# A change to a kernel

A Trainium2 kernel in Tile for eight cores. Each change is traced through the code before it is run; then its result is given, and at the end why.

## The inputs

From the reference program:

~~~python
D_MODEL = 1024
BATCH = 1
SEQ = 1024
DEPTH = 1
D_MIX = D_MODEL
D_CONV = D_MIX // 2
CONV_GROUPS = 8
D_GLA = D_MIX - D_CONV
GLA_HEADS = 4
HEAD_V = D_GLA // GLA_HEADS
HEAD_K = HEAD_V // 2
D_GLA_K = GLA_HEADS * HEAD_K
GATE_RANK = 16
GATE_NORMALIZER = 16.0
CHUNK = 64
D_FF = 2816
CONV_WIDTH = 3
EPS = 1e-6
SPLIT_SIZES = (D_CONV, D_CONV, D_CONV,
               D_GLA_K, D_GLA_K, D_GLA, D_GLA,
               GATE_RANK, GATE_RANK)
D_IN = sum(SPLIT_SIZES)
kernel_name = "hybrid_shortconv_gla_convffn_encoder"
_drawn_inputs = setup_float32
def setup_float32(seed: int = 0) -> dict:
    key = jax.random.key(0)
    ks = jax.random.split(key, 20)
    f32 = jnp.float32
    nrm = lambda k, shape, scale: jax.random.normal(k, shape, f32) * scale
    gain = lambda k, shape: 1.0 + 0.05 * jax.random.normal(k, shape, f32)
    return {
        "x": jax.random.normal(ks[0], (BATCH, SEQ, D_MODEL), f32),
        "norm_mix_pre": gain(ks[1], (DEPTH, D_MODEL)),
        "norm_mix_post": gain(ks[2], (DEPTH, D_MODEL)),
        "norm_ffn_pre": gain(ks[3], (DEPTH, D_MODEL)),
        "norm_ffn_post": gain(ks[4], (DEPTH, D_MODEL)),
        "w_in": nrm(ks[5], (DEPTH, D_MODEL, D_IN), D_MODEL ** -0.5),
        "conv_a": nrm(ks[6], (DEPTH, CONV_WIDTH, D_CONV), CONV_WIDTH ** -0.5),
        "gate_up_fwd": nrm(ks[7], (DEPTH, GATE_RANK, D_GLA_K), GATE_RANK ** -0.5),
        "gate_bias_fwd": nrm(ks[8], (DEPTH, D_GLA_K), 0.1),
        "gate_up_bwd": nrm(ks[9], (DEPTH, GATE_RANK, D_GLA_K), GATE_RANK ** -0.5),
        "gate_bias_bwd": nrm(ks[10], (DEPTH, D_GLA_K), 0.1),
        "gla_head_norm": gain(ks[11], (DEPTH, HEAD_V)),
        "w_out": nrm(ks[12], (DEPTH, D_MIX, D_MODEL), D_MIX ** -0.5),
        "w_up": nrm(ks[13], (DEPTH, D_MODEL, 2 * D_FF), D_MODEL ** -0.5),
        "conv_ffn": nrm(ks[14], (DEPTH, CONV_WIDTH, 2 * D_FF), CONV_WIDTH ** -0.5),
        "w_down": nrm(ks[15], (DEPTH, D_FF, D_MODEL), D_FF ** -0.5),
    }
def setup_float32(seed=0):
    import zlib
    import numpy as np
    out = dict(_drawn_inputs(seed))
    spreads = {}
    factors = {'gate_bias_fwd': 4.621, 'gate_bias_bwd': 4.306}
    for name, (base, spread) in spreads.items():
        noise = np.random.default_rng([zlib.crc32(name.encode()), seed]).standard_normal(out[name].shape)
        drawn = base * np.exp(spread * noise) if base else spread * noise
        out[name] = jnp.asarray(drawn.astype(out[name].dtype))
    for name, factor in factors.items():
        out[name] = (out[name] * factor).astype(out[name].dtype)
    return out
def setup_inputs():
    return {k: jnp.asarray(v).astype(jnp.bfloat16) for k, v in setup_float32(0).items()}
~~~

## The kernel

This version passes the check below.

~~~python
import math
import concourse.bass as bass
from concourse import mybir
from concourse.libnrt import (
    TRN2_NUM_CORES_PER_NODE,
    PhysicalAddress,
    get_dma_mask_from_physical,
    logical_to_physical_core_id,
)
from concourse.kernels.custom_comms.operand import DstId, remote_transfer
BF = mybir.dt.bfloat16
F32 = mybir.dt.float32
ACT = mybir.ActivationFunctionType
OP = mybir.AluOpType
ET = mybir.EngineType
P = 128
T = 1024
D = 1024
KT = 8
DFF = 2816
HF = DFF // 2
NF = HF // P
EPS = 1e-6
OWN = 130
OWX = 132
def input_shard_spec():
    return {
        "gate_up_fwd": (None, None, ("core_a", "core_b")),
        "gate_up_bwd": (None, None, ("core_a", "core_b")),
        "gate_bias_fwd": (None, ("core_a", "core_b")),
        "gate_bias_bwd": (None, ("core_a", "core_b")),
    }
class Peers:
    def __init__(self, arm):
        self.r = arm.logical % 8
        self.base = arm.logical - self.r
        self.par = arm.node_id_4 & 1
        self.me = arm.pa.phys
    def phys(self, r):
        return logical_to_physical_core_id(self.base + r, self.par, trn_type="TRN2")
    def mask(self, r):
        return get_dma_mask_from_physical(self.me, self.phys(r))
    def mask_from(self, a, b):
        return get_dma_mask_from_physical(self.phys(a), self.phys(b))
    def send(self, r, mask, sem, src, dst):
        pa = PhysicalAddress.from_phys(self.phys(r))
        return remote_transfer(
            dst_ids=[DstId(rid=pa.rid, pnc=pa.pnc)],
            dma_engine_mask=mask,
            remote_sem=sem.sem,
            src=src,
            dst=dst,
        )
    def spread(self, n=2):
        taken, masks = 0, {}
        order = sorted(range(8), key=lambda d: bin(self.mask(d)).count("1"))
        for d in order:
            free = self.mask(d) & ~taken
            mine = [e for e in range(16) if free >> e & 1][:n]
            assert len(mine) == n
            masks[d] = sum(1 << e for e in mine)
            taken |= masks[d]
        return masks
def kernel(tc, ins, outs):
    nc = tc.nc
    x = ins["x"][0]
    w_in = ins["w_in"][0]
    w_out = ins["w_out"][0]
    w_up = ins["w_up"][0]
    w_down = ins["w_down"][0]
    out = outs[0][0]
    groups = [list(range(8))]
    pid = nc.partition_id()
    head = pid // 2
    u = pid % 2
    import contextlib
    with contextlib.ExitStack() as st:
        st.enter_context(nc.allow_low_precision("bf16 operands"))
        st.enter_context(nc.allow_non_contiguous_dma("weight column slices"))
        const = st.enter_context(tc.sbuf_pool(name="const", bufs=1))
        wts = st.enter_context(tc.sbuf_pool(name="wts", bufs=1))
        act = st.enter_context(tc.sbuf_pool(name="act", bufs=1))
        work = st.enter_context(tc.sbuf_pool(name="work", bufs=2))
        psum = st.enter_context(tc.psum_pool(name="ps", bufs=8))
        def ps(shape, dt=F32):
            return psum.tile(shape, dt, tag="ps", name="ps")
        mst = contextlib.ExitStack()
        mix = mst.enter_context(tc.sbuf_pool(name="mix", bufs=1))
        def after(inst, other):
            tc.add_manual_dep(
                inst.ins, other.ins.name,
                mybir.DependencyInfo(mybir.DependencyClass.Sync, mybir.DependencyReason.DATA),
                reason="bounded prefetch",
            )
        xts = [mix.tile([P, D], BF, tag="xt", bufs=8, name="xt") for _ in range(8)]
        xw = act.tile([P, D], BF, name="xw")
        prowA = const.tile([10, P], BF, name="prowA")
        wr = mix.tile([P, KT, 224], BF, tag="wr", name="wr")
        w_in_k = w_in.rearrange("(k p) c -> p k c", p=P)
        for i in range(8):
            nc.sync.dma_start(out=xts[i][:], in_=x[i * P:(i + 1) * P, :])
            if i == 0:
                nc.sync.dma_start(out=prowA[0:8, :], in_=ins["norm_mix_pre"][0].rearrange("(k p) -> k p", p=P))
            if i == 1:
                nc.sync.dma_start(out=wr[:, :, 0:64], in_=w_in_k[:, :, bass.ds(pid * 64 + 2048, 64)])
                nc.sync.dma_start(out=wr[:, :, 64:96], in_=w_in_k[:, :, 3072:3104])
        nc.sync.dma_start(out=wr[:, :, 160:224], in_=w_in_k[:, :, bass.ds(head * 64 + 1792, 64)])
        nc.sync.dma_start(out=wr[:, :, 96:160], in_=w_in_k[:, :, bass.ds(head * 64 + 1536, 64)])
        nc.sync.dma_start(out=xw[:], in_=x[bass.ds(pid * P, P), :])
        nc.scalar.preload_act_table_set("natural_log_exp_and_others")
        warm = mix.tile([P, D], BF, tag="junk", bufs=1, name="junk")
        nc.vector.memset(warm[:], 0.0)
        wps = ps([P, 512])
        for _ in range(4):
            nc.tensor.matmul(wps[:], warm[:, 0:P], warm[:, 0:512], start=True, stop=True)
        ident = const.tile([P, P], BF, name="ident")
        nc.gpsimd.memset(ident[:], 1.0)
        nc.gpsimd.affine_select(
            out=ident[:], in_=ident[:], pattern=[[1, P]], compare_op=OP.is_equal,
            fill=0.0, base=0, channel_multiplier=-1,
        )
        prow = const.tile([102, P], BF, name="prow")
        gup = const.tile([32, P], BF, name="gup")
        nc.gpsimd.memset(gup[:], 0.0)
        gp = nc.gpsimd
        gp.dma_start(out=prowA[8:9, 0:64], in_=ins["gate_bias_fwd"][0:1, :])
        gp.dma_start(out=prowA[8:9, 64:128], in_=ins["gate_bias_bwd"][0:1, :])
        gp.dma_start(out=gup[0:16, 0:64], in_=ins["gate_up_fwd"][0])
        gp.dma_start(out=gup[16:32, 64:128], in_=ins["gate_up_bwd"][0])
        gp.dma_start(out=prowA[9:10, :], in_=ins["gla_head_norm"][0:1, :])
        w2 = wts.tile([P, KT, 2048], BF, tag="wbig", name="w2")
        cf = ins["conv_ffn"][0]
        rows = [
            (66, 78, ins["conv_a"][0].rearrange("t (k p) -> (t k) p", p=P)),
            (78, 86, ins["norm_mix_post"][0].rearrange("(k p) -> k p", p=P)),
            (86, 94, ins["norm_ffn_pre"][0].rearrange("(k p) -> k p", p=P)),
            (94, 102, ins["norm_ffn_post"][0].rearrange("(k p) -> k p", p=P)),
        ]
        for t in range(3):
            rows.append((11 * t, 11 + 11 * t, cf[t, bass.ds(u * HF, HF)].rearrange("(k p) -> k p", p=P)))
            rows.append((33 + 11 * t, 44 + 11 * t, cf[t, bass.ds(u * HF + DFF, HF)].rearrange("(k p) -> k p", p=P)))
        for c0, s0 in ((1536, 2560), (1792, 2816), (0, 512), (512, 1024), (1024, 0), (256, 768), (768, 1280), (1280, 256)):
            nc.sync.dma_start(out=w2[:, :, c0:c0 + 256], in_=w_in_k[:, :, s0:s0 + 256])
            for a, b, src in rows[:2]:
                nc.sync.dma_start(out=prow[a:b, :], in_=src)
            rows = rows[2:]
        dgp = const.tile([P, KT, P], BF, name="dgp")
        wo = wts.tile([P, KT, D], BF, tag="wmid", name="wo")
        wo_v = w_out.rearrange("(k p) c -> p k c", p=P)
        pieces = []
        for k2 in range(8):
            pieces.append(nc.sync.dma_start(out=wo[:, k2:k2 + 1, :], in_=wo_v[:, k2:k2 + 1, :]))
        wug = wts.tile([P, KT, HF], BF, name="wug")
        wuv = wts.tile([P, KT, HF], BF, name="wuv")
        w_up_k = w_up.rearrange("(k p) c -> p k c", p=P)
        def bounded(inst, n=3):
            after(inst, pieces[-n])
            pieces.append(inst)
        held = []
        for c0 in range(0, HF, 256):
            n = min(256, HF - c0)
            for wt, o0 in ((wug, 0), (wuv, DFF)):
                d_ = nc.sync.dma_start(out=wt[:, :, c0:c0 + n], in_=w_up_k[:, :, bass.ds(u * HF + (o0 + c0), n)])
                bounded(d_)
                if len(pieces) == 9:
                    held.append(d_)
        ones_d = const.tile([P, P], BF, name="ones_d")
        nc.vector.memset(ones_d[:], 1.0 / D)
        ones_e = const.tile([P, P], BF, name="ones_e")
        nc.vector.memset(ones_e[:], 1.0 / P)
        sgn = const.tile([P, 2], F32, name="sgn")
        nc.vector.memset(sgn[0:64, 0:1], 1.0 / 16)
        nc.vector.memset(sgn[64:128, 0:1], -1.0 / 16)
        nc.vector.memset(sgn[0:64, 1:2], -1.0 / 16)
        nc.vector.memset(sgn[64:128, 1:2], 1.0 / 16)
        epsc = const.tile([P, 1], F32, name="epsc")
        nc.vector.memset(epsc[:], EPS)
        mhalf = const.tile([P, 2], F32, name="mhalf")
        nc.vector.memset(mhalf[:], -0.5)
        lnq = const.tile([P, 1], F32, name="lnq")
        nc.vector.memset(lnq[:], math.log(0.125))
        g_pre_t = const.tile([P, 8], F32, name="g_pre_t")
        g_pre = g_pre_t[:]
        pB = const.tile([P, 2], F32, name="pB")
        bias = pB[:, 0:1]
        hnorm = pB[:, 1:2]
        def gpre():
            ptp = ps([P, 8], BF)
            nc.tensor.transpose(ptp[:], prowA[0:8, :], ident[0:8, 0:8])
            nc.vector.tensor_copy(g_pre_t[:], ptp[:])
        def biases():
            ptb = ps([P, 10], BF)
            nc.tensor.transpose(ptb[:], prowA[:], ident[0:10, 0:10])
            nc.vector.tensor_copy(pB[:], ptb[:, 8:10])
        def rsqrt(dst, src, eps, tmp=None):
            t_ = dst if tmp is None else tmp
            nc.scalar.activation(t_, src, ACT.Ln, bias=epsc[:] if eps else 0.0)
            nc.scalar.activation(dst, t_, ACT.Exp, scale=-0.5)
        o_got = act.tile([P, 4, OWN], BF, name="o_got")
        h2 = act.tile([P, KT, OWN], BF, name="h2")
        g_got = act.tile([P, NF, P], BF, name="g_got")
        cst = st.enter_context(contextlib.ExitStack())
        cc = cst.enter_context(
            tc.collective(replica_groups=groups, shared_outs=[o_got[:], h2[:], g_got[:]], sems=3)
        )
        s_o, s_h, s_g = cc.sems
        def arms():
            return tc.SwitchCoreId([ET.Pool], n=TRN2_NUM_CORES_PER_NODE)
        wa = wts.tile([P, KT, 224], BF, name="wa")
        def wv():
            nc.vector.tensor_tensor(
                wa[:, :, 0:96], wr[:, :, 0:96], g_pre.unsqueeze(2).broadcast_to([P, KT, 96]), OP.mult)
        def wqk():
            nc.gpsimd.tensor_tensor(
                wa[:, :, 96:224], wr[:, :, 96:224], g_pre.unsqueeze(2).broadcast_to([P, KT, 128]), OP.mult)
        dup = const.tile([P, 2, 2, 64], BF, name="dup")
        for a in range(2):
            nc.gpsimd.tensor_copy(dup[:, a, :, :], ident[:, 64 * a:64 * a + 64].unsqueeze(1).broadcast_to([P, 2, 64]))
        xT = act.tile([P, KT, T + 4], BF, tag="xT", name="xT")
        nc.vector.memset(xT[:, :, 0:2], 0.0)
        nc.vector.memset(xT[:, :, T + 2:T + 4], 0.0)
        ms = const.tile([P, 9], F32, name="ms")
        rs = const.tile([P, 9], F32, name="rs")
        rs2 = const.tile([P, 8], F32, name="rs2")
        vtok = mix.tile([P, 8, 64], BF, name="vtok")
        lrT = mix.tile([32, T + 1], BF, name="lrT")
        nc.vector.memset(lrT[:, 0:1], 0.0)
        X = mix.tile([P, T], F32, name="X")
        Xc = X[:].rearrange("p (c t) -> p c t", t=P)
        q_in = mix.tile([P, T], BF, name="q_in")
        k_in = mix.tile([P, T], BF, name="k_in")
        ktok = mix.tile([P, 8, P], BF, name="ktok")
        lnx = const.tile([P, 9], F32, name="lnx")
        qk = [None] * 4
        lrps = [None] * 2
        vls = [None] * 8
        grs = [None] * 8
        lrts = [None] * 8
        def stats(i, eng=nc.scalar):
            src = xts[i] if i < 8 else xw
            vec = eng is nc.vector
            junk = mix.tile([P, D], BF, tag="junkv" if vec and i < 8 else "junk", bufs=1, name="junk")
            if vec:
                nc.vector.scalar_tensor_tensor(junk[:], src[:], 1.0 / D, src[:], OP.mult, OP.mult, accum_out=ms[:, i:i + 1])
            else:
                nc.scalar.activation(junk[:], src[:], ACT.Square, scale=1.0 / 32, accum_out=ms[:, i:i + 1])
        def roots(i, n=1):
            rsqrt(rs[:, i:i + n], ms[:, i:i + n], EPS, tmp=lnx[:, i:i + n])
        def rootp(i):
            nc.gpsimd.tensor_scalar(lnx[:, i:i + 2], ms[:, i:i + 2], EPS, 0.0, OP.add, OP.add)
            nc.gpsimd.tensor_tensor(rs[:, i:i + 2], lnx[:, i:i + 2], mhalf[:], OP.pow)
        def root2(i):
            nc.gpsimd.tensor_tensor(rs2[:, i:i + 2], rs[:, i:i + 2], rs[:, i:i + 2], OP.mult)
        def transp(i):
            xt = xts[i]
            tp = ps([P, KT, P], BF)
            for k in range(KT):
                nc.tensor.transpose(tp[:, k, :], xt[:, k * P:(k + 1) * P], ident[:])
            nc.vector.tensor_copy(xT[:, :, 2 + i * P:2 + (i + 1) * P], tp[:])
        def vlm(i):
            if i % 2 == 0:
                vt_ = ps([P, 192 + P])
                vls[i] = vls[i + 1] = vt_[:, 0:192].rearrange("p (a c) -> p a c", a=2)
                grs[i] = grs[i + 1] = vt_[:, 192:192 + P]
            vl = vls[i][:, i % 2, :]
            for k in range(KT):
                nc.tensor.matmul(vl, xT[:, k, 2 + i * P:2 + (i + 1) * P], wa[:, k, 0:96], start=k == 0, stop=k == KT - 1)
        def gram(i):
            for k in range(KT):
                xc = xT[:, k, 2 + i * P:2 + (i + 1) * P]
                nc.tensor.matmul(grs[i], xc, xc, start=k == 0, stop=k == KT - 1)
        def gdiag(i):
            gd = mix.tile([P, P], BF, tag="gd", bufs=2, name="gd")
            nc.vector.scalar_tensor_tensor(gd[:], grs[i], 1.0 / D, ident[:], OP.mult, OP.mult, accum_out=ms[:, i:i + 1])
        def lrt_(i):
            lrt = mix.tile([P, 32], BF, tag="lrt", bufs=3, name="lrt")
            nc.scalar.activation(lrt[:], vls[i][:, i % 2, 64:96], ACT.Copy, scale=rs[:, i:i + 1])
            lrts[i] = lrt
        def vt(i):
            nc.vector.tensor_tensor(
                vtok[:, i:i + 2, :], vls[i][:, :, 0:64], rs2[:, i:i + 2].unsqueeze(2).broadcast_to([P, 2, 64]), OP.mult)
        def lrm(i):
            hf = i // 4
            if i % 4 == 0:
                lrps[hf] = ps([32, 512], BF)
            nc.tensor.transpose(lrps[hf][:, (i % 4) * P:(i % 4 + 1) * P], lrts[i][:], ident[:])
            if i % 4 == 3:
                nc.scalar.copy(lrT[:, 1 + hf * 512:1 + (hf + 1) * 512], lrps[hf][:])
        kqp, kqs = [None] * 2, [None] * 2
        def kqm(hf, k0, k1):
            if k0 == 0:
                kqp[hf] = ps([P, 512])
            for k in range(k0, k1):
                nc.tensor.matmul(
                    kqp[hf][:], wa[:, k, 96:224],
                    xT[:, k, 2 + hf * 512:2 + (hf + 1) * 512], start=k == 0, stop=k == KT - 1)
        def kqc(hf):
            kqs[hf] = mix.tile([P, 512], BF, tag="kqs", bufs=2, name="kqs")
            nc.scalar.copy(kqs[hf][:], kqp[hf][:])
        def kqd(hf):
            for a in (1, 0):
                qk[2 * hf + a] = ps([P, 512])
                nc.tensor.matmul(qk[2 * hf + a][:], dup[:, a, :, :].rearrange("p d f -> p (d f)"), kqs[hf][:], start=True, stop=True)
        pres = [None] * 2
        eqk = [None] * 2
        def prem(hf):
            pre = ps([P, 512])
            nc.tensor.matmul(pre[0:64, :], gup[:, 0:64], lrT[:, 1 + hf * 512:513 + hf * 512], start=True, stop=True)
            nc.tensor.matmul(pre[64:128, :], gup[:, 64:128], lrT[:, hf * 512:512 + hf * 512], start=True, stop=True)
            pres[hf] = pre
        abs_, mns = [None] * 2, [None] * 2
        def gate_abs(hf):
            ab = mix.tile([P, 512], F32, tag="ab", bufs=2, name="ab")
            nc.scalar.activation(ab[:], pres[hf][:], ACT.Abs, bias=bias)
            abs_[hf] = ab
        def gate_ex(hf):
            nc.scalar.activation(abs_[hf][:], abs_[hf][:], ACT.Exp, scale=-1.0)
        def gate_ln(hf):
            nc.scalar.activation(abs_[hf][:], abs_[hf][:], ACT.Ln, bias=1.0)
        def gate_min(hf):
            mn = mix.tile([P, 512], F32, tag="mn", bufs=2, name="mn")
            nc.vector.tensor_scalar(mn[:], pres[hf][:], bias, 0.0, OP.add, OP.min)
            mns[hf] = mn
        def gate_scan(hf):
            sl = slice(hf * 512, (hf + 1) * 512)
            mn = mns[hf]
            nc.vector.tensor_tensor_scan(
                X[:, sl], mn[:], abs_[hf][:], 0.0 if hf == 0 else X[:, 511:512], OP.add, OP.subtract)
        def gate_dd(hf):
            dd = mns[hf][:].rearrange("p (c t) -> p c t", t=P)
            nc.vector.tensor_tensor(
                dd, Xc[:, 4 * hf:4 * hf + 4, :],
                Xc[:, 4 * hf:4 * hf + 4, 64:65].broadcast_to([P, 4, P]), OP.subtract,
            )
        eks, eqs = [None] * 2, [None] * 2
        def gate_ek(hf):
            eks[hf] = mix.tile([P, 512], BF, tag="ee", bufs=4, name="ek")
            nc.scalar.activation(eks[hf][:], mns[hf][:], ACT.Exp, scale=sgn[:, 1:2])
        def gate_eq(hf):
            eqs[hf] = mix.tile([P, 512], BF, tag="ee", bufs=4, name="eq")
            nc.scalar.activation(eqs[hf][:], mns[hf][:], ACT.Exp, scale=sgn[:, 0:1], bias=lnq[:])
        def kscaled(hf):
            sl = slice(hf * 512, (hf + 1) * 512)
            nc.vector.tensor_tensor(k_in[:, sl], qk[2 * hf + 1][:], eks[hf][:], OP.mult)
        def qscaled(hf):
            sl = slice(hf * 512, (hf + 1) * 512)
            nc.vector.tensor_tensor(q_in[:, sl], qk[2 * hf][:], eqs[hf][:], OP.mult)
        def ktm(hf):
            kt = ps([P, 4, P], BF)
            for c in range(4):
                nc.tensor.transpose(kt[:, c, :], k_in[:, (4 * hf + c) * P:(4 * hf + c + 1) * P], ident[:])
            nc.scalar.copy(ktok[:, 4 * hf:4 * hf + 4, :], kt[:])
        am = mix.tile([P, 2, 8, P], BF, tag="wr", name="am")
        scs = {}
        def scm(hf, d):
            sc = ps([P, 4, P])
            for c in range(4):
                cs = slice((4 * hf + c) * P, (4 * hf + c + 1) * P)
                nc.tensor.matmul(sc[:, c, :], k_in[64 * d:64 * d + 64, cs], q_in[64 * d:64 * d + 64, cs], start=True, stop=True)
            scs[hf, d] = sc
        def amc(hf, d):
            dst = am[:, d, 4 * hf:4 * hf + 4, :]
            if d == 0 or hf == 0:
                nc.scalar.copy(dst, scs[hf, d][:])
            else:
                nc.vector.tensor_copy(dst, scs[hf, d][:])
            sg = 1 if d == 0 else -1
            nc.gpsimd.affine_select(
                out=dst, in_=dst, pattern=[[0, 4], [sg, P]], compare_op=OP.is_ge,
                fill=0.0, base=0, channel_multiplier=-sg,
            )
        hO = act.tile([P, KT, OWX], BF, name="hO")
        xo = act.tile([P, KT, OWX], BF, name="xo")
        ms0 = const.tile([P, OWN], F32, name="ms0")
        emr = const.tile([P, OWN], BF, name="emr")
        rown = const.tile([P, OWX], F32, name="rown")
        def own_x():
            nc.gpsimd.tensor_copy(xo[:], xT[:, :, bass.ds(pid * P, OWX)])
            sq = mix.tile([P, KT, OWX], BF, tag="junk", bufs=1, name="junk")
            nc.vector.tensor_tensor(sq[:], xo[:], xo[:], OP.mult)
            nc.gpsimd.tensor_tensor(hO[:], xo[:], g_pre.unsqueeze(2).broadcast_to([P, KT, OWX]), OP.mult)
            return sq
        def own_ms(sq):
            msp = ps([P, OWX])
            for k in range(KT):
                nc.tensor.matmul(msp[:], ones_d[:], sq[:, k, :], start=k == 0, stop=k == KT - 1)
            return msp
        def own_ln(msp):
            nc.scalar.activation(rown[:], msp[:], ACT.Ln, bias=epsc[:])
        def own_exp(msp):
            nc.scalar.activation(rown[:], rown[:], ACT.Exp, scale=-0.5)
        def own_m(msp):
            nc.scalar.activation(ms0[:], msp[:, 1:131], ACT.Identity, bias=epsc[:])
        def own_scale():
            nc.gpsimd.tensor_tensor(hO[:], hO[:], rown[:].unsqueeze(1).broadcast_to([P, KT, OWX]), OP.mult)
        arg = const.tile([P, 2, 8], F32, name="arg")
        fac = const.tile([P, 2, 8], F32, name="fac")
        dec = const.tile([P, 8], F32, name="dec")
        kvs = mix.tile([P, 8, 64], F32, tag="ab", bufs=2, name="ab")
        sp = mix.tile([P, 8, 64], BF, name="sp")
        osb = mix.tile([P, 8, OWN], BF, tag="junkv", bufs=1, name="junk")[0:64, :, :]
        def args():
            nc.gpsimd.tensor_tensor(arg[0:64, 0, 1:8], Xc[0:64, 1:8, 64], Xc[0:64, 0:7, 127], OP.subtract)
            nc.gpsimd.tensor_tensor(arg[64:128, 0, 0:7], Xc[64:128, 0:7, 64], Xc[64:128, 1:8, 0], OP.subtract)
            nc.gpsimd.tensor_tensor(arg[0:64, 1, :], Xc[0:64, :, 127], Xc[0:64, :, 64], OP.subtract)
            nc.gpsimd.tensor_tensor(arg[64:128, 1, ::-1], Xc[64:128, :, 0], Xc[64:128, :, 64], OP.subtract)
        def facs():
            nc.scalar.activation(fac[:], arg[:], ACT.Exp, scale=sgn[:, 0:1])
        def decs():
            nc.gpsimd.tensor_tensor(dec[0:64, :], fac[0:64, 0, :], fac[0:64, 1, :], OP.mult)
            nc.gpsimd.tensor_tensor(dec[64:128, :], fac[64:128, 0, ::-1], fac[64:128, 1, :], OP.mult)
        kvh = []
        def kvm(hf):
            if hf == 0:
                kvh.append(ps([P, 8, 64]))
            kv = kvh[0]
            for c in range(4 * hf, 4 * hf + 4):
                nc.tensor.matmul(kv[0:64, c, :], ktok[:, c, 0:64], vtok[:, c, :], start=True, stop=True)
                nc.tensor.matmul(kv[64:128, 7 - c, :], ktok[:, c, 64:128], vtok[:, c, :], start=True, stop=True)
        def states(fills):
            kv = kvh[0]
            nc.vector.tensor_tensor(kvs[:], kv[:], fac[:, 1, :].unsqueeze(2).broadcast_to([P, 8, 64]), OP.mult)
            for n in range(1, 7):
                nc.vector.scalar_tensor_tensor(kvs[:, n, :], kvs[:, n - 1, :], dec[:, n:n + 1], kvs[:, n, :], OP.mult, OP.add)
                if n < 5:
                    spc(n - 1)
                fills[n]()
            nc.vector.tensor_tensor(
                sp[0:64, 5:8, :], kvs[0:64, 4:7, :], fac[0:64, 0, 5:8].unsqueeze(2).broadcast_to([64, 3, 64]), OP.mult)
            nc.vector.tensor_tensor(
                sp[64:128, 0:3, :], kvs[64:128, 6:3:-1, :], fac[64:128, 0, 0:3].unsqueeze(2).broadcast_to([64, 3, 64]), OP.mult)
        def spc(n):
            nc.scalar.mul(sp[0:64, n + 1, :], kvs[0:64, n, :], fac[0:64, 0, n + 1:n + 2])
            nc.scalar.mul(sp[64:128, 6 - n, :], kvs[64:128, n, :], fac[64:128, 0, 6 - n:7 - n])
        ops_ = [None] * 2
        def om(hf):
            op = ps([64, 4, P])
            for c in range(4):
                cc_ = 4 * hf + c
                nc.tensor.matmul(op[:, c, :], vtok[:, cc_, :], am[:, 0, cc_, :], start=c == 0, stop=False, skip_group_check=True)
                nc.tensor.matmul(op[:, c, :], vtok[:, cc_, :], am[:, 1, cc_, :], start=False, stop=False, skip_group_check=True)
            ops_[hf] = op
        def oi(hf):
            op = ops_[hf]
            for c in range(4):
                cc_ = 4 * hf + c
                cs = slice(cc_ * P, (cc_ + 1) * P)
                nc.tensor.matmul(op[:, c, :], sp[:, cc_, :], q_in[:, cs], start=False, stop=True, skip_group_check=True)
        def oc(hf):
            op = ops_[hf]
            if hf == 0:
                cp = nc.scalar.copy
                cp(osb[0:64, 0:4, 1:129], op[:])
                cp(osb[0:64, 1:5, 0], op[:, :, 127])
                return cp(osb[0:64, 0:3, 129], op[:, 1:4, 0])
            cp = nc.vector.tensor_copy
            cp(osb[0:64, 4:8, 1:129], op[:])
            cp(osb[0:64, 5:8, 0], op[:, 0:3, 127])
            return cp(osb[0:64, 3:7, 129], op[:, :, 0])
        yT = act.tile([P, KT, OWN], BF, name="yT")
        cv = act.tile([P, 4, 3, OWX], BF, name="cv")
        mcv = act.tile([P, 4, OWX], BF, name="mcv")
        dg = act.tile([P, 3, 4, P], BF, name="dg")
        sgo = act.tile([P, 4, OWN], BF, name="sgo")
        pT = const.tile([P, 102], F32, name="pT")
        pgs = [None] * 2
        egs = [None] * 2
        def params():
            ptp2 = ps([P, 102], BF)
            nc.tensor.transpose(ptp2[:], prow[:], ident[0:102, 0:102])
            nc.vector.tensor_copy(pT[:], ptp2[:])
        def convm(j):
            pj = ps([P, 3, OWX])
            for a in range(3):
                c0 = 512 * a + j * P
                for k in range(KT):
                    nc.tensor.matmul(pj[:, a, :], w2[:, k, c0:c0 + P], hO[:, k, :], start=k == 0, stop=k == KT - 1)
            nc.scalar.copy(cv[:, j, :, :], pj[:])
            nc.gpsimd.tensor_tensor(mcv[:, j, :], cv[:, j, 0, :], cv[:, j, 1, :], OP.mult)
        def diag(j, n):
            for t in range(3):
                nc.gpsimd.tensor_tensor(
                    dg[:, t, j:j + n, :], ident[:].unsqueeze(1).broadcast_to([P, n, P]),
                    pT[:, 66 + 4 * t + j:66 + 4 * t + j + n].unsqueeze(2).broadcast_to([P, n, P]), OP.mult)
        def convt(j, n):
            yp = ps([P, n, OWN])
            for jj in range(n):
                for t in range(3):
                    nc.tensor.matmul(yp[:, jj, :], dg[:, t, j + jj, :], mcv[:, j + jj, t:t + OWN], start=t == 0, stop=t == 2)
            nc.vector.tensor_tensor(yT[:, j:j + n, :], yp[:], cv[:, j:j + n, 2, 1:131], OP.mult)
        def gom(j2):
            pg = ps([P, 2, OWN])
            for jj in range(2):
                c0 = 1536 + (2 * j2 + jj) * P
                for k in range(KT):
                    nc.tensor.matmul(pg[:, jj, :], w2[:, k, c0:c0 + P], hO[:, k, 1:131], start=k == 0, stop=k == KT - 1)
            pgs[j2] = pg
        def goa(j2):
            eg = work.tile([P, 2, OWN], F32, tag="eg", bufs=2, name="eg")
            nc.scalar.activation(eg[:], pgs[j2][:], ACT.Abs)
            nc.scalar.activation(eg[:], eg[:], ACT.Exp, scale=-1.0)
            nc.scalar.activation(eg[:], eg[:], ACT.Ln, bias=1.0)
            egs[j2] = eg
        def gob(j2):
            eg, pg = egs[j2], pgs[j2]
            nc.vector.scalar_tensor_tensor(eg[:], pg[:], 0.0, eg[:], OP.min, OP.subtract)
            nc.scalar.activation(eg[:], eg[:], ACT.Exp)
        def goc(j2):
            nc.vector.scalar_tensor_tensor(sgo[:, 2 * j2:2 * j2 + 2, :], egs[j2][:], hnorm, pgs[j2][:], OP.mult, OP.mult)
        def warmup(n):
            wt_ = ps([P, 512])
            for _ in range(n):
                nc.tensor.matmul(wt_[:], ident[:], w2[:, 0, 0:512], start=True, stop=True)
        V, A = nc.vector, nc.scalar
        with tc.manual_schedule(engines={ET.PE, ET.Activation, ET.DVE, ET.Pool}):
            nc.gpsimd.memset(arg[:], 0.0)
            nc.gpsimd.memset(sp[:], 0.0)
            nc.gpsimd.memset(osb[0:64, 0, 0:1], 0.0)
            nc.gpsimd.memset(osb[0:64, 7, OWN - 1:OWN], 0.0)
            transp(0)
            gpre()
            stats(0)
            transp(1)
            stats(1)
            rootp(0)
            root2(0)
            wv()
            transp(2)
            stats(2)
            vlm(0)
            vlm(1)
            lrt_(0)
            lrt_(1)
            transp(3)
            vlm(2)
            lrm(0)
            lrm(1)
            stats(4)
            transp(4)
            vlm(3)
            gram(3)
            gdiag(3)
            stats(6)
            rootp(2)
            root2(2)
            wqk()
            vt(0)
            transp(5)
            vlm(4)
            stats(7)
            lrt_(2)
            lrt_(3)
            transp(6)
            vlm(5)
            gram(5)
            gdiag(5)
            vt(2)
            lrm(2)
            lrm(3)
            roots(4, 2)
            transp(7)
            vlm(6)
            biases()
            prem(0)
            lrt_(4)
            lrt_(5)
            kqm(0, 0, 2)
            roots(6, 2)
            vlm(7)
            root2(4)
            sq = own_x()
            root2(6)
            lrm(4)
            lrm(5)
            gate_abs(0)
            kqm(0, 2, 4)
            lrt_(6)
            lrt_(7)
            gate_ex(0)
            gate_min(0)
            lrm(6)
            lrm(7)
            msp = own_ms(sq)
            gate_ln(0)
            gate_scan(0)
            prem(1)
            gate_abs(1)
            own_ln(msp)
            kqm(0, 4, 8)
            gate_ex(1)
            own_exp(msp)
            own_scale()
            kqm(1, 0, 8)
            gate_ln(1)
            own_m(msp)
            gate_min(1)
            gate_dd(0)
            gate_scan(1)
            kqc(0)
            gate_ek(0)
            kqc(1)
            gate_eq(0)
            kqd(0)
            kqd(1)
            gate_dd(1)
            args()
            gate_ek(1)
            gate_eq(1)
            facs()
            decs()
            nc.gpsimd.tensor_scalar(emr[:], ms0[:], EPS, 0.0, OP.mult, OP.add)
            kscaled(0)
            vt(4)
            kscaled(1)
            qscaled(0)
            vt(6)
            qscaled(1)
            gom(0)
            ktm(0)
            params()
            ktm(1)
            scm(0, 0)
            scm(0, 1)
            diag(0, 2)
            kvm(0)
            kvm(1)
            amc(0, 0)
            amc(0, 1)
            scm(1, 0)
            scm(1, 1)
            gom(1)
            g_post, g_ffn = pT[:, 78:86], pT[:, 86:94]
            ones_x = const.tile([P, KT, P], BF, name="ones_x")
            ones_z = const.tile([P, KT, P], BF, name="ones_z")
            gpf = const.tile([P, KT], F32, name="gpf")
            xog = act.tile([P, KT, OWN], BF, name="xog")
            side = []
            for m in range(KT):
                side.append((ones_x[:, m, :], ones_d[:], g_post[:, m:m + 1], 2.0))
                side.append((ones_z[:, m, :], ones_d[:], g_post[:, m:m + 1], g_post[:, m:m + 1]))
            def fill(n, eng=nc.vector):
                for _ in range(min(n, len(side))):
                    dst, src, a, b = side.pop(0)
                    eng.tensor_scalar(dst, src, a, b, OP.mult, OP.mult)
            def xogp(a, b):
                for m in range(a, b):
                    nc.gpsimd.tensor_scalar(xog[:, m, :], xo[:, m, 1:131], g_ffn[:, m:m + 1], 0.0, OP.mult, OP.add)
            nop = lambda: None
            states({1: lambda: amc(1, 0), 2: lambda: amc(1, 1), 3: nop, 4: nop, 5: nop, 6: nop})
            fill(8)
            nc.gpsimd.tensor_tensor(gpf[:], g_post, g_ffn, OP.mult)
            convm(0)
            om(0)
            om(1)
            goa(0)
            oi(0)
            oi(1)
            oc(0)
            oc_last = oc(1)
            after(held[0], oc_last)
            diag(2, 2)
            for arm in arms():
                pe = Peers(arm)
                masks = pe.spread()
                hh, uu = pe.r // 2, pe.r % 2
                cc.remote_dma_fused([
                    pe.send(d, masks[d], s_o, osb[0:64, d, :], o_got[64 * uu:64 * uu + 64, hh, :]) for d in range(8)
                ])
            goa(1)
            gob(0)
            gob(1)
            convm(1)
            goc(0)
            goc(1)
            xogp(0, 4)
            convm(2)
            convt(0, 2)
            convm(3)
            zps = [ps([P, 3, OWN]) for _ in range(3)]
            grp = ((0, 3), (3, 3), (6, 2))
            def zm(g, ks):
                g0, gn = grp[g]
                for m in range(gn):
                    for k in ks:
                        nc.tensor.matmul(
                            zps[g][:, m, :], wo[:, k, (g0 + m) * P:(g0 + m + 1) * P], yT[:, k, :],
                            start=m == 0 and k == 0, stop=k == KT - 1, skip_group_check=True)
            cc.wait_inc(s_o, 16, acquire=[o_got[:]])
            osq = act.tile([P, 4, OWN], BF, name="osq")
            og = act.tile([P, 4, OWN], BF, name="og")
            rh = act.tile([P, 4, OWN], BF, name="rh")
            osq_i = nc.vector.tensor_tensor(osq[:], o_got[:], o_got[:], OP.mult)
            pms = []
            for j2 in range(2):
                pm = ps([P, 2, OWN])
                for jj in range(2):
                    nc.tensor.matmul(pm[:, jj, :], ones_e[:], osq[:, 2 * j2 + jj, :], start=True, stop=False)
                    nc.tensor.matmul(pm[:, jj, :], ones_e[:], emr[:], start=False, stop=True)
                pms.append(pm)
            nc.vector.tensor_tensor(og[:], o_got[:], sgo[:], OP.mult)
            for j2 in range(2):
                lt = work.tile([P, 2, OWN], F32, tag="eg", bufs=2, name="eg")
                rsqrt(rh[:, 2 * j2:2 * j2 + 2, :], pms[j2][:], 0.0, tmp=lt[:])
            for g in range(3):
                zm(g, (0, 1))
            convt(2, 1)
            convt(3, 1)
            for k in (2, 3):
                for g in range(3):
                    zm(g, (k,))
            for j2 in range(2):
                nc.vector.tensor_tensor(
                    yT[:, 4 + 2 * j2:6 + 2 * j2, :], og[:, 2 * j2:2 * j2 + 2, :], rh[:, 2 * j2:2 * j2 + 2, :], OP.mult)
            xogp(4, KT)
            fill(8)
        mst.close()
        ffn = st.enter_context(tc.sbuf_pool(name="ffn", bufs=1, reuse_waits="tile"))
        zg = ffn.tile([P, KT, OWN], BF, name="zg")
        zf = ffn.tile([P, KT, OWN], BF, name="zf")
        zq = ffn.tile([P, KT, OWN], BF, name="zq")
        zb = ffn.tile([P, KT, OWN], BF, name="zb")
        xz = ffn.tile([P, NF * P], BF, tag="gb", name="gb")[:, 0:KT * OWN].rearrange("p (k t) -> p k t", k=KT)
        with tc.manual_schedule(engines={ET.PE, ET.Activation, ET.DVE, ET.Pool}):
            s1, s2, s3 = ps([P, OWN]), ps([P, OWN]), ps([P, OWN])
            sums = {1: (s1, zq, lambda m: ones_d[:]), 2: (s2, xz, lambda m: ones_x[:, m, :]), 3: (s3, zq, lambda m: ones_z[:, m, :])}
            def sm(a, g):
                dst, src, w_ = sums[a]
                g0, gn = grp[g]
                for m in range(g0, g0 + gn):
                    nc.tensor.matmul(dst[:], w_(m), src[:, m, :], start=m == 0, stop=m == KT - 1)
            for g, (g0, gn) in enumerate(grp):
                zm(g, (4, 5, 6, 7))
                gs = slice(g0, g0 + gn)
                if g == 2:
                    nc.scalar.activation(zq[:, gs, :], zps[g][:, 0:gn, :], ACT.Square)
                nc.scalar.copy(zb[:, gs, :], zps[g][:, 0:gn, :])
                if g < 2:
                    nc.vector.tensor_tensor(zq[:, gs, :], zb[:, gs, :], zb[:, gs, :], OP.mult)
                nc.vector.tensor_tensor(xz[:, gs, :], zb[:, gs, :], xo[:, gs, 1:131], OP.mult)
                nc.gpsimd.tensor_tensor(zf[:, gs, :], zb[:, gs, :], gpf[:, gs].unsqueeze(2).broadcast_to([P, gn, OWN]), OP.mult)
            for a, g in ((1, 0), (3, 0), (2, 0), (1, 1), (3, 1), (1, 2), (3, 2), (2, 1), (2, 2)):
                sm(a, g)
            dz = const.tile([P, OWN], F32, name="dz")
            dzb = const.tile([P, OWN], BF, name="dzb")
            lnz = const.tile([P, OWN], F32, name="lnz")
            rzb = const.tile([P, OWN], BF, name="rzb")
            s0 = const.tile([P, OWN], F32, name="s0")
            nc.scalar.activation(lnz[:], s1[:], ACT.Ln, bias=epsc[:])
            nc.scalar.activation(dz[:], lnz[:], ACT.Exp, scale=0.5)
            nc.scalar.activation(dzb[:], lnz[:], ACT.Exp, scale=0.5)
            nc.vector.scalar_tensor_tensor(s0[:], s1[:], EPS, ms0[:], OP.add, OP.mult)
            nc.vector.tensor_tensor(s0[:], s0[:], s3[:], OP.add)
            s4 = const.tile([P, OWN], F32, name="s4")
            xs = ffn.tile([P, NF * P], BF, tag="ga", name="ga")[:, 0:KT * OWN].rearrange("p (k t) -> p k t", k=KT)
            def zstep(eng, a, b, add):
                if add:
                    eng.tensor_tensor(zf[:, a:b, :], zf[:, a:b, :], xs[:, a:b, :], OP.add)
                else:
                    eng.tensor_tensor(xs[:, a:b, :], xog[:, a:b, :], dzb[:].unsqueeze(1).broadcast_to([P, b - a, OWN]), OP.mult)
            zstep(nc.gpsimd, 0, 2, False)
            zstep(nc.gpsimd, 0, 2, True)
            nc.vector.tensor_tensor(s4[:], s2[:], dz[:], OP.mult)
            zstep(nc.vector, 2, 5, False)
            nc.vector.tensor_tensor(s0[:], s0[:], s4[:], OP.add)
            rx = const.tile([P, OWN], BF, name="rx")
            lnr = const.tile([P, OWN], F32, name="lnr")
            rsqrt(rx[:], s0[:], 0.0, tmp=lnr[:])
            nc.scalar.activation(rzb[:], lnz[:], ACT.Exp, scale=-0.5)
            warmup(6)
            zstep(nc.vector, 5, 8, False)
            zstep(nc.vector, 2, 5, True)
            zstep(nc.vector, 5, 8, True)
            h2o = ffn.tile([P, KT, OWN], BF, name="h2o")
            for a in range(2):
                ks = slice(4 * a, 4 * a + 4)
                h2_last = nc.vector.tensor_tensor(h2o[:, ks, :], zf[:, ks, :], rx[:].unsqueeze(1).broadcast_to([P, 4, OWN]), OP.mult)
            for g0, gn in grp:
                zp = zps[g0 // 3]
                for m in range(gn):
                    zg_last = nc.scalar.mul(zg[:, g0 + m, :], zb[:, g0 + m, :], g_post[:, g0 + m:g0 + m + 1])
            nc.scalar.preload_act_table_set("silu_and_others")
            nc.gpsimd.tensor_tensor(
                dgp[:], ident[:].unsqueeze(1).broadcast_to([P, KT, P]),
                pT[:, 94:102].unsqueeze(2).broadcast_to([P, KT, P]), OP.mult)
        x2 = ffn.tile([P, KT, P], BF, name="x2")
        x2t = ffn.tile([P, D], BF, name="x2t")
        all_a = ffn.tile([P, 4, D], BF, name="all_a")
        all_b = ffn.tile([P, 4, D], BF, name="all_b")
        for arm in arms():
            pe = Peers(arm)
            cc.remote_dma_fused([pe.send(pe.r ^ 1, pe.mask(pe.r ^ 1), s_h, h2o[:], h2[:])])
        cc.wait_inc(s_h, 16, acquire=[h2[:]])
        wda = wts.tile([P, 16, D], BF, tag="wbig", name="wda")
        wdb = wts.tile([P, 6, D], BF, tag="wmid", name="wdb")
        def wd(k):
            return wda[:, k, :] if k < 16 else wdb[:, k - 16, :]
        for k in range(2 * NF):
            first = u * HF + k * P if k < NF else HF - u * HF + (k - NF) * P
            d_ = nc.sync.dma_start(out=wd(k), in_=w_down[bass.ds(first, P), :])
            bounded(d_, 4)
            if k == 0:
                after(d_, zg_last)
        g_own = ffn.tile([P, NF * P], BF, tag="ga", name="ga")[:].rearrange("p (k t) -> p k t", k=NF)
        g_oth = ffn.tile([P, NF * P], BF, tag="gb", name="gb")[:].rearrange("p (k t) -> p k t", k=NF)
        ups = {}
        def up_own(i, half):
            wt = (wug, wuv)[half]
            up = ps([P, 2, OWN])
            for k in range(KT):
                nc.tensor.matmul(up[:, 0, :], wt[:, k, i * P:(i + 1) * P], h2o[:, k, :], start=k == 0, stop=k == KT - 1, skip_group_check=True)
            ups[i, half] = up
        def up_peer(i, half):
            wt = (wug, wuv)[half]
            up = ups[i, half]
            for k in range(KT):
                nc.tensor.matmul(up[:, 1, :], wt[:, k, i * P:(i + 1) * P], h2[:, k, :], start=k == 0, stop=k == KT - 1, skip_group_check=True)
        for i in range(3):
            for half in range(2):
                up_own(i, half)
        for t_, e_ in ((all_a, nc.vector), (all_b, nc.gpsimd)):
            after(e_.memset(t_[:].rearrange("p a b -> p (a b)").bitcast(F32), 0.0), h2_last)
        nc.vector.tensor_tensor(x2[:], zg[:, :, 1:129], rzb[:, 1:129].unsqueeze(1).broadcast_to([P, KT, P]), OP.mult)
        xp = ps([P, D], BF)
        for m in range(KT):
            nc.tensor.transpose(xp[:, m * P:(m + 1) * P], x2[:, m, :], ident[:])
        nc.vector.tensor_tensor(x2t[:], xp[:], xw[:], OP.add)
        for i in range(NF):
            us = []
            for half in range(2):
                if i >= 3:
                    up_own(i, half)
                up_peer(i, half)
                up = ups[i, half]
                b0 = 33 * half + i
                w = [pT[:, b0 + 11 * t:b0 + 11 * t + 1] for t in range(3)]
                cu = ffn.tile([P, 2, P], F32, tag="cu%d" % half, bufs=2, name="cu")
                nc.scalar.activation(cu[:], up[:, :, 1:129], ACT.Copy, scale=w[1])
                if half == 1 and i < 8:
                    cw = ffn.tile([P, 2, P], BF, tag="cw", bufs=2, name="cw")
                    nc.scalar.activation(cw[:], up[:, :, 0:128], ACT.Copy, scale=w[0])
                else:
                    cw = None
                    nc.vector.scalar_tensor_tensor(cu[:], up[:, :, 0:128], w[0], cu[:], OP.mult, OP.add)
                nc.vector.scalar_tensor_tensor(cu[:], up[:, :, 2:130], w[2], cu[:], OP.mult, OP.add)
                us.append(cu)
            if cw is not None:
                nc.gpsimd.tensor_tensor(us[1][:], us[1][:], cw[:], OP.add)
            sg_ = ffn.tile([P, 2, P], F32, tag="sg", bufs=2, name="sg")
            silu_last = nc.scalar.activation(sg_[:], us[0][:], ACT.Silu)
            pool_ = nc.vector if i == NF - 1 else nc.gpsimd
            g_last = pool_.tensor_tensor(g_oth[:, i, :], sg_[:, 1, :], us[1][:, 1, :], OP.mult)
            pool_.tensor_tensor(g_own[:, i, :], sg_[:, 0, :], us[1][:, 0, :], OP.mult)
            if i in (3, 7, 10):
                a = {3: 0, 7: 4, 10: 8}[i]
                for arm in arms():
                    pe = Peers(arm)
                    cc.remote_dma_fused([
                        pe.send(pe.r ^ 1, pe.mask(pe.r ^ 1), s_g, g_oth[:, a:i + 1, :], g_got[:, a:i + 1, :])
                    ])
        cc.wait_inc(s_g, 48, acquire=[g_got[:]])
        cst.close()
        cc = cst.enter_context(tc.collective(replica_groups=groups, shared_outs=[all_a[:], all_b[:]], sems=4))
        s_f = cc.sems
        with tc.issue_after(silu_last.ins):
            nc.scalar.preload_act_table_set("natural_log_exp_and_others")
        y2 = [[ps([P, 4, 64]) for _ in range(2)] for _ in range(2)]
        st = [None] * 2
        tpp = [None] * 2
        r2 = const.tile([P, 2], F32, name="r2")
        fin = ffn.tile([P, D], BF, name="fin")
        yb = ffn.tile([P, 2, KT, 64], BF, name="yb")
        ysq = ffn.tile([P, 2, KT, 64], BF, name="ysq")
        yr = ffn.tile([P, 512], BF, name="yr")
        alls = (all_a, all_b)
        def down(h, k0, k1):
            for k in range(k0, k1):
                src = (g_own[:, k, 64 * h:64 * h + 64] if k < NF else g_got[:, k - NF, 64 * h:64 * h + 64])
                for m in range(KT):
                    nc.tensor.matmul(
                        y2[h][m // 4][:, m % 4, :], wd(k)[:, m * P:(m + 1) * P], src,
                        start=k == 0 and m % 4 == 0, stop=k == 2 * NF - 1, skip_group_check=True)
        def evac(h):
            nc.vector.tensor_copy(yb[:, h, 0:4, :], y2[h][0][:])
            nc.scalar.activation(ysq[:, h, 4:8, :], y2[h][1][:], ACT.Square)
            nc.vector.tensor_copy(yb[:, h, 4:8, :], y2[h][1][:])
            nc.scalar.activation(ysq[:, h, 0:4, :], y2[h][0][:], ACT.Square)
        def turn(h):
            rows = slice(64 * h, 64 * h + 64)
            st[h] = ps([P, 1])
            tpp[h] = [ps([P, 512]) for _ in range(2)]
            for m in range(4):
                nc.tensor.matmul(tpp[h][0][rows, m * P:(m + 1) * P], yb[:, h, m, :], dgp[:, m, :], start=True, stop=True)
            for m in (4, 5, 6, 7, 0, 1, 2, 3):
                nc.tensor.matmul(st[h][rows, :], ysq[:, h, m, :], ones_d[:, 0:1], start=m == 4, stop=m == 3)
            for m in range(4, KT):
                nc.tensor.matmul(tpp[h][1][rows, (m - 4) * P:(m - 3) * P], yb[:, h, m, :], dgp[:, m, :], start=True, stop=True)
        def last(h):
            rows = slice(64 * h, 64 * h + 64)
            rsqrt1_ = r2[rows, 0:1]
            nc.scalar.activation(r2[rows, 1:2], st[h][rows, :], ACT.Ln, bias=epsc[rows, :])
            nc.scalar.activation(rsqrt1_, r2[rows, 1:2], ACT.Exp, scale=-0.5)
            nc.scalar.activation(yr[rows, :], tpp[h][1][rows, :], ACT.Copy, scale=rsqrt1_)
            nc.vector.scalar_tensor_tensor(fin[rows, 0:512], tpp[h][0][rows, :], rsqrt1_, x2t[rows, 0:512], OP.mult, OP.add)
            nc.vector.tensor_tensor(fin[rows, 512:1024], yr[rows, :], x2t[rows, 512:1024], OP.add)
        def give(h):
            rows = slice(64 * h, 64 * h + 64)
            for arm in arms():
                pe = Peers(arm)
                if pe.r != 0:
                    q = pe.r % 2
                    cc.remote_dma_fused([
                        pe.send(0, pe.mask(0), s_f[2 * h + q], fin[rows, :], alls[h][64 * q:64 * q + 64, pe.r // 2, :])
                    ])
                elif h == 0:
                    cc.wait_entry_barrier(synchronizes=[])
        ov = out.rearrange("(j q h t) f -> h q t j f", j=4, q=2, h=2)
        def store(h):
            nc.sync.dma_start(out=ov[h, 0, :, 0, :], in_=fin[64 * h:64 * h + 64, :])
            for q in range(2):
                for arm in arms():
                    pe = Peers(arm)
                    if pe.r == 0:
                        n = sum(bin(pe.mask_from(a, 0)).count("1") for a in range(q, 8, 2) if a)
                        cc.wait_inc(s_f[2 * h + q], n, acquire=[alls[h][64 * q:64 * q + 64, :, :]])
                j0 = 1 - q
                nc.sync.dma_start(out=ov[h, q, :, j0:4, :], in_=alls[h][64 * q:64 * q + 64, j0:4, :])
        with tc.manual_schedule(engines={ET.PE, ET.Activation, ET.DVE}):
            down(0, 0, NF)
            down(1, 0, 6)
            down(0, NF, 2 * NF)
            evac(0)
            down(1, 6, NF)
            turn(0)
            last(0)
            down(1, NF, 2 * NF)
            evac(1)
            turn(1)
            last(1)
        for h in range(2):
            give(h)
        for h in range(2):
            store(h)
~~~

## The check

Each version is built for the chip and then run in the instruction-level simulator with its race detector on. The run must end, and the outputs must be finite and agree with the reference within bounds. A version can fail by a data race, a semaphore race, a deadlock, NaN or inf, wrong values, a read of memory that it has not written, or a refusal by the build. The simulator fills memory that was never written with NaN and refuses most reads of bytes that still belong to an earlier tile. Tile gives a tile its slot at its first write; tiles of one tag take their slots in the order in which the code first writes them, while other ready work may be reordered; a deadlock over slots is found when the kernel is built. The race detector takes semaphore waits and drains, with what follows from them, as order. Queue order serves between TensorE's matmuls and transposes, except in the row-tile case below; on another engine it does not order a compute instruction's write after an earlier compute instruction's read, whatever the distance. It also counts as data races, when nothing orders them, two engines on one PSUM bank and 32-partition quadrant, reads included; two matmuls from different row tiles of one tiling mode into one bank and quadrant; and two Pool instructions in which different Q7 cores both read or both write the same 16 partitions, the cores being counted from each operand's start partition. A wait on an engine's compute instruction covers its earlier compute instructions. Most reads of SBUF or PSUM bytes last written under another tensor's name are refused, padding included.

## Change 1, to the kernel above

~~~diff
--- before.py
+++ after.py
@@ -234,12 +234,11 @@
         qk = [None] * 4
         lrps = [None] * 2
         vls = [None] * 8
-        grs = [None] * 8
         lrts = [None] * 8
         def stats(i, eng=nc.scalar):
             src = xts[i] if i < 8 else xw
             vec = eng is nc.vector
-            junk = mix.tile([P, D], BF, tag="junkv" if vec and i < 8 else "junk", bufs=1, name="junk")
+            junk = mix.tile([P, D], BF, tag="junk", bufs=1, name="junk")
             if vec:
                 nc.vector.scalar_tensor_tensor(junk[:], src[:], 1.0 / D, src[:], OP.mult, OP.mult, accum_out=ms[:, i:i + 1])
             else:
@@ -259,19 +258,10 @@
             nc.vector.tensor_copy(xT[:, :, 2 + i * P:2 + (i + 1) * P], tp[:])
         def vlm(i):
             if i % 2 == 0:
-                vt_ = ps([P, 192 + P])
-                vls[i] = vls[i + 1] = vt_[:, 0:192].rearrange("p (a c) -> p a c", a=2)
-                grs[i] = grs[i + 1] = vt_[:, 192:192 + P]
+                vls[i] = vls[i + 1] = ps([P, 2, 96])
             vl = vls[i][:, i % 2, :]
             for k in range(KT):
                 nc.tensor.matmul(vl, xT[:, k, 2 + i * P:2 + (i + 1) * P], wa[:, k, 0:96], start=k == 0, stop=k == KT - 1)
-        def gram(i):
-            for k in range(KT):
-                xc = xT[:, k, 2 + i * P:2 + (i + 1) * P]
-                nc.tensor.matmul(grs[i], xc, xc, start=k == 0, stop=k == KT - 1)
-        def gdiag(i):
-            gd = mix.tile([P, P], BF, tag="gd", bufs=2, name="gd")
-            nc.vector.scalar_tensor_tensor(gd[:], grs[i], 1.0 / D, ident[:], OP.mult, OP.mult, accum_out=ms[:, i:i + 1])
         def lrt_(i):
             lrt = mix.tile([P, 32], BF, tag="lrt", bufs=3, name="lrt")
             nc.scalar.activation(lrt[:], vls[i][:, i % 2, 64:96], ACT.Copy, scale=rs[:, i:i + 1])
@@ -284,8 +274,8 @@
             if i % 4 == 0:
                 lrps[hf] = ps([32, 512], BF)
             nc.tensor.transpose(lrps[hf][:, (i % 4) * P:(i % 4 + 1) * P], lrts[i][:], ident[:])
-            if i % 4 == 3:
-                nc.scalar.copy(lrT[:, 1 + hf * 512:1 + (hf + 1) * 512], lrps[hf][:])
+        def lrcp(hf):
+            nc.scalar.copy(lrT[:, 1 + hf * 512:1 + (hf + 1) * 512], lrps[hf][:])
         kqp, kqs = [None] * 2, [None] * 2
         def kqm(hf, k0, k1):
             if k0 == 0:
@@ -532,64 +522,64 @@
             lrt_(0)
             lrt_(1)
             transp(3)
+            stats(3)
             vlm(2)
             lrm(0)
             lrm(1)
             stats(4)
             transp(4)
-            vlm(3)
-            gram(3)
-            gdiag(3)
-            stats(6)
             rootp(2)
             root2(2)
-            wqk()
-            vt(0)
+            vlm(3)
+            stats(5)
             transp(5)
             vlm(4)
-            stats(7)
             lrt_(2)
             lrt_(3)
+            vt(0)
             transp(6)
             vlm(5)
-            gram(5)
-            gdiag(5)
-            vt(2)
             lrm(2)
             lrm(3)
             roots(4, 2)
+            stats(6)
             transp(7)
+            vt(2)
             vlm(6)
             biases()
+            lrcp(0)
             prem(0)
+            stats(7, V)
+            wqk()
+            kqm(0, 0, 2)
             lrt_(4)
             lrt_(5)
-            kqm(0, 0, 2)
+            vlm(7)
+            sq = own_x()
             roots(6, 2)
-            vlm(7)
             root2(4)
-            sq = own_x()
             root2(6)
+            lrt_(6)
+            lrt_(7)
             lrm(4)
             lrm(5)
+            kqm(0, 2, 4)
             gate_abs(0)
-            kqm(0, 2, 4)
-            lrt_(6)
-            lrt_(7)
-            gate_ex(0)
             gate_min(0)
             lrm(6)
             lrm(7)
+            lrcp(1)
+            gate_ex(0)
             msp = own_ms(sq)
-            gate_ln(0)
-            gate_scan(0)
             prem(1)
             gate_abs(1)
+            gate_ln(0)
             own_ln(msp)
+            own_exp(msp)
+            own_scale()
+            gate_scan(0)
             kqm(0, 4, 8)
             gate_ex(1)
-            own_exp(msp)
-            own_scale()
             kqm(1, 0, 8)
             gate_ln(1)
             own_m(msp)
@@ -601,6 +591,7 @@
             kqc(1)
             gate_eq(0)
             kqd(0)
+            gom(0)
             kqd(1)
             gate_dd(1)
             args()
@@ -615,7 +606,6 @@
             qscaled(0)
             vt(6)
             qscaled(1)
-            gom(0)
             ktm(0)
             params()
             ktm(1)
~~~

### Trace

1. Hunks in order.
 - `grs` goes.
 - `stats` uses tag "junk" (mix, bufs=1) for both engines.
 - `vlm` allocates `ps([P, 2, 96])`; `gram`, `gdiag` and tag "gd" go.
 - `lrm` loses its evacuation, which becomes `lrcp(hf)`.
 - The manual schedule is reordered. `stats(3)` and `stats(5)` are added on ACT, and `stats(7, V)` runs on DVE. `wqk`, `vt(0)`, `vt(2)`, `own_x`, `roots(6, 2)`, `lrt_(6)`, `lrt_(7)`, `own_exp`, `own_scale` and `gate_scan(0)` move.
 - `gom(0)` moves between `kqd(0)` and `kqd(1)`.

2. Who writes each column of `ms` now? Columns 0 to 6 come from ACT Square with scale 1/32, so the sum is of x²/1024. Column 7 comes from the DVE form `1.0 / D, src, OP.mult, OP.mult, accum_out`, the same quantity. `rootp(0)` follows `stats(0)` and `stats(1)`. `rootp(2)` follows `stats(2)` and `stats(3)`. `roots(4, 2)` follows `stats(4)` and `stats(5)`. `roots(6, 2)` follows `stats(6)` and `stats(7, V)`. All eight columns are written before their root reads them. `rs2`: `root2(4)` and `root2(6)` both follow their `roots`, and `vt(4)`, `vt(6)` come much later. `vt(0)` follows `root2(0)`, and `vt(2)` follows `root2(2)`.

3. The DVE `stats(7, V)`: both tensor inputs are `src[:]`, starting at partition 0, so the two-quadrant hang case does not apply. Both are in SBUF, and the accumulator goes to an F32 column.

4. Tag "junk", one slot. The first writes run warm, stats 0 to 6 (ACT), stats 7 (DVE), then `sq` in `own_x` (DVE). `stats(7, V)` needs ACT's `stats(6)` to finish. That sits behind `roots(4, 2)` and `lrt_(2)`/`lrt_(3)`, which need only PE's `vlm(3)` and Pool's `rootp(2)`, neither behind `stats(7, V)` on DVE. `sq` takes the slot after `stats(7, V)`, whose junk has no reader. `sq` is [P, 8, 132] BF, 2112 bytes, above the 2048 of the others; the slot is sized to the larger tile. It is written whole before `own_ms` reads it. Tag "junkv" now serves `osb` alone, and no scheduled stats used it before either.

5. PSUM group layout in `vlm`. The tile is 2·96·4 = 768 bytes, one bank. `vlm(1)` starts with start=True and clears the bank's bits, but the first half is already complete and only its data is read. Every read of a pair comes after both halves: `lrt_(0)` after `vlm(1)`, `lrt_(2)` after `vlm(3)`, `lrt_(4)` after `vlm(5)`, `lrt_(6)` after `vlm(7)`. ACT's `lrt_` and DVE's `vt` read the same bank, but they touch one tensor, and the framework orders two engines on one bank of a tensor.

6. `lrps` and `lrT`. `lrps[0]` gets four transposes at columns 0, 128, 256, 384 by `lrm(3)`, and `lrcp(0)` then writes `lrT[:, 1:513]`. `prem(0)` reads 1:513 and 0:512; column 0 was memset. `lrcp(1)` follows `lrm(7)` and writes 513:1025, and `prem(1)` reads 513:1025 and 512:1024. No read precedes its writer.

7. Tag "lrt", bufs=3. The new order is `lrt_(4)`, `lrt_(5)`, `lrt_(6)`, `lrt_(7)`, and only then `lrm(4)`. Four tiles are alive in code order against three slots. Does this close a cycle? Tile 7's slot comes from tile 4, released when `lrm(4)` on PE has read it. So ACT stops at `lrt_(7)` until PE does `lrm(4)`. PE's earlier work is `transp(7)`, `vlm(6)`, the `biases` transpose, `prem(0)`, `kqm(0, 0, 2)` and `vlm(7)`. `prem(0)` needs `lrcp(0)`, ahead of `lrt_(4)` on ACT. `kqm(0, 0, 2)` needs Pool's `wqk`, which needs `g_pre` and `wr`. `vlm(7)` needs the DVE copy of `transp(7)`. `lrm(4)` itself reads `lrts[4]`, written before the stall. None of these sits behind `lrt_(7)`, so PE reaches `lrm(4)`.

8. Does `lrm(4)` get its own PSUM slot while ACT is stalled? Live tiles then: vls 4/5, vls 6/7, pre 0, kqp 0. With `lrps[1]` that is five of eight. `lrps[0]` was freed by `lrcp(0)`, and the `biases` tile by DVE. The slot wait is therefore one-directional. If the manual order holds per engine, as its `engines=` set indicates, the builder can take `lrm(4)` before `lrt_(7)`. How strictly it walks across engines is not printed; this is the residual risk.

9. PSUM count afterwards. After `lrcp(1)` and `gate_min(0)`: vls 4/5, vls 6/7, kqp 0, then msp, pre 1, kqp 1 makes six. By `kqd(0)`, `own_m`, `gate_min(1)`, `kqc(0)` and `kqc(1)` have freed four, leaving two. `kqd(0)` gives four, `gom(0)` five, `kqd(1)` seven. `ktm(0)` comes after `kscaled`, `vt` and `qscaled` free six. Early, at `transp(7)`: vls 2/3, vls 4/5, lrps 0 and tp, four. The peak is seven, within eight.

10. `own_x` now precedes `roots(6, 2)`. It reads `xT[:, :, bass.ds(pid * P, OWX)]`, whose last block is the copy of `transp(7)`, earlier. `hO` takes `g_pre`, and `own_scale` follows `own_exp`. `gom(0)` reads `hO` after `own_scale`, and `w2` from DMA. On Pool, copy, multiply and `root2` all start at partition 0 over 128 partitions, so each Q7 core stays on its own 16.

11. Gate order. `gate_abs(0)`, `gate_min(0)`, `gate_ex(0)`, `gate_ln(0)`, `gate_scan(0)` keep their data order. `gate_abs(1)` takes the second "ab" slot; the third, `kvs`, comes after both scans. `gate_scan(1)` reads `X[:, 511:512]` after `gate_scan(0)`. ACT reads `pres[0]` in `gate_abs(0)` and DVE in `gate_min(0)`, the same tensor, hence ordered.

12. `wqk` moved. It writes `wa[:, :, 96:224]` before `kqm(0, 0, 2)`, and `vlm` reads only 0:96, written by `wv`. `am` takes tag "wr" only after `wqk` has read it. Removing "gd" only frees space.

13. Weighing. Every moved read keeps its writer, PSUM peaks at seven, and no operand is illegal. The riskiest new access is `lrt_(7)` with four tiles in three slots; it closes because `nc.tensor.transpose(lrps[hf]..., lrts[i][:], ident[:])` for i=4 sits on PE with nothing before it that needs `lrt_(7)`. The forecast is a pass, with a slot deadlock at build as the leading alternative.

Verdict before the run: it passes the check (chance of passing: 85 in 100).

### Result

The version passed the check.

## Why change 1 passed

A near version deadlocked:

~~~text
concourse.bass_interp.DeadlockException: Deadlock detected!
Tile junk_459 (needed by I-460, InstTensorScalarPtr from kernel.py::243) is waiting for a slot of tag 'junkv' of pool 'mix' (bufs=1); all of that tag's slots are held by junk_258.
If the tiles on a line above must be live at the same time, raise bufs= for their tag or give some of them another tag.
Core 0, ins I-194, InstDMACopy from kernel.py::163 deadlocked waiting for instruction I-765, InstTensorCopy from kernel.py::449 to complete in instruction I-194
Core 0, ins I-195, InstDMACopy from kernel.py::163 deadlocked waiting for instruction I-194, InstDMACopy from kernel.py::163 to start in instruction I-195
[cut]
~~~

From that version to this one:

~~~diff
--- before.py
+++ after.py
@@ -239,5 +239,5 @@
             src = xts[i] if i < 8 else xw
             vec = eng is nc.vector
-            junk = mix.tile([P, D], BF, tag="junkv" if vec and i < 8 else "junk", bufs=1, name="junk")
+            junk = mix.tile([P, D], BF, tag="junk", bufs=1, name="junk")
             if vec:
                 nc.vector.scalar_tensor_tensor(junk[:], src[:], 1.0 / D, src[:], OP.mult, OP.mult, accum_out=ms[:, i:i + 1])
@@ -551,9 +551,9 @@
             prem(0)
             stats(7, V)
+            wqk()
             kqm(0, 0, 2)
             lrt_(4)
             lrt_(5)
             vlm(7)
-            wqk()
             sq = own_x()
             roots(6, 2)
~~~

The easiest place to break is the slot for the scratch tile of `stats(7, V)`. `osb` has tag "junkv", `bufs=1`. Its first write is `nc.gpsimd.memset(osb[0:64, 0, 0:1], 0.0)` at the top of the first manual schedule, and it stays live until the `s_o` send reads it.

In the near version the tag expression gives `stats(7, V)` "junkv" too. The message shows `junk_459`, from an InstTensorScalarPtr, waiting for that slot, held by `junk_258`. The latter is `osb`: it carries `name="junk"` and is the only other tile of that tag that the schedule writes. `osb` is released only after `oc(1)` and the send, whose data depends on `rs[:, 7]` and so on `stats(7, V)`: a cycle. I-194 waiting for the InstTensorCopy I-765 fits `after(held[0], oc_last)`.

Here `tag="junk"` puts the scratch behind the short-lived scratch of `stats(6)`, whose only user is its own activation, and `sq` follows it. The unmodified kernel carried the same expression but called no `stats(i, V)`, so `osb` was alone.

That the first write takes the slot comes from the check's text; that the slot is freed after the last user is not stated there, but fits the message, which names `junk_258` as the holder. Moving `wqk()` ahead of `kqm(0, 0, 2)` also makes `wa[:, k, 96:224]` written before it is read. The near version's read before write was not run, being hidden by the deadlock.

On a chip. No chip run of this version is shown, and a pass in the simulator leaves that open.

The trace in hindsight. The forecast was right. Step 4 decided it: one "junk" slot passing from `stats(6)` to `stats(7, V)` to `sq`, with `osb` alone on "junkv". It did not spell out that `osb` holds "junkv" from the top of the schedule. Step 12 closed the `wqk` read. Steps 7 and 8 doubted four `lrt` tiles in three slots; the pass settles that no slot deadlock arises there. Step 8 rested on a guess about how the builder walks engines. The seven-tile PSUM peak recounts correctly. Step 4 says too much with "need only": `lrt_(3)` is the fourth tile of tag "lrt" in three slots, so it also waits for `lrm(0)`. That transpose is earlier on PE and does not need `stats(7, V)`, so the step's conclusion holds.

To carry over. When a scratch write is moved to another engine and thereby to another tag, check which tile already holds that tag's slots at that point and whether its release depends on the scratch's own result. An early memset of an edge column starts the holding, long before the main write.
